# A change to a kernel

A Trainium2 kernel in raw Bass. Each change is traced through the code before it is run; then its result is given, and at the end why.

## The inputs

From the reference program:

~~~python
D_MODEL = 1024
BATCH = 1
SEQ = 512
DEPTH = 1
MIX_WIDTH = D_MODEL
SB_WIDTH = D_MODEL // 2
SB_HEADS = 8
SB_HEAD_DIM = SB_WIDTH // SB_HEADS
POOL_WIDTH = MIX_WIDTH - SB_WIDTH
POOL_WINDOWS = (2, 4, 8, 16)
POOL_GROUPS = len(POOL_WINDOWS)
POOL_GROUP_DIM = POOL_WIDTH // POOL_GROUPS
IN_WIDTH = 3 * SB_WIDTH + POOL_WIDTH
D_FF = -(-8 * D_MODEL // (3 * 256)) * 256
Q_BLOCK = 128
N_MOD = 6
EPS = 1e-6
CHUNK = 64
SSD_EXPAND = 2
SSD_INNER = SSD_EXPAND * D_MODEL
SSD_HEAD_DIM = 64
SSD_HEADS = SSD_INNER // SSD_HEAD_DIM
SSD_GROUPS = 4
SSD_HPG = SSD_HEADS // SSD_GROUPS
SSD_STATE = 128
SSD_CONV = 4
SSD_XBC = SSD_INNER + 2 * SSD_GROUPS * SSD_STATE
SCONV_DIM = D_MODEL
SCONV_K = 3
FFN_HIDDEN = ((8 * D_MODEL + 767) // 768) * 256
IN_SIZES = (SSD_INNER, SSD_XBC, SSD_HEADS, SCONV_DIM, SCONV_DIM, SCONV_DIM, D_MODEL, D_MODEL)
IN_DIM = sum(IN_SIZES)
IN_SPLITS = tuple(int(v) for v in np.cumsum(IN_SIZES)[:-1])
_drawn_inputs = setup_inputs
def setup_inputs(seed=0):
    out = dict(first_inputs(seed))
    for name, value in second_inputs(seed + 1).items():
        if name != "x":
            out[name + "_2"] = value
    return out
def setup_inputs(seed=0):
    import zlib
    import numpy as np
    out = dict(_drawn_inputs(seed))
    spreads = {}
    factors = {'b_cond': 2.863, 'ssd_conv_b_2': 8.0, 'ssd_norm_w_2': 2.842, 'norm_ffn_w_2': 2.799}
    for name, (base, spread) in spreads.items():
        noise = np.random.default_rng([zlib.crc32(name.encode()), seed]).standard_normal(out[name].shape)
        drawn = base * np.exp(spread * noise) if base else spread * noise
        out[name] = __import__('jax').numpy.asarray(drawn.astype(out[name].dtype))
    for name, factor in factors.items():
        out[name] = (out[name] * factor).astype(out[name].dtype)
    return out
~~~

## The kernel

This version passes the check below. Parts that the changes do not touch are left out, as marked.

~~~python
from contextlib import ExitStack
import concourse.bass as bass
from concourse import mybir
F32 = mybir.dt.float32
F32R = mybir.dt.float32r
ALU = mybir.AluOpType
ACT = mybir.ActivationFunctionType
P = 128
T = 512
D = 1024
KT = D // P
FT = 2816 // P
NCH = T // P
EPS = 1e-6
RING = 4
R0 = 4
LEAD = 3
HEADS = 8
# ... lines 19 to 26 left out
QKVU = ["q0", "k0", "v0", "q1", "k1", "v1", "u0", "q2", "k2", "v2", "u1", "q3", "k3", "v3", "u2", "u3"]
EARLY = 4
BETWEEN = [("v1",), ("u0",), ("q2", "k2"), ("v2", "u1"), ("q3", "k3"), ("v3",), ("u2",), ("u3",)]
def nth(kind, p):
# ... lines 31 to 38 stand in the diff
U_GU2, U_DN2, U_END = 212, 256, 288
STEPS = 2 * KT
BESIDE = {0: ("sc", 2), 1: ("sc", 3), 2: ("sc", 4), 3: ("bc", 1), 4: ("sc", 5), 5: ("sc", 6), 6: ("sc", 7), 7: ("bc", 2),
          8: ("pj", 0), 9: ("pj", 1), 10: ("pj", 2), 11: ("bc", 3), 12: ("pj", 3), 13: ("pj", 4), 14: ("pj", 5), 15: ("pj", 6)}
PARTS_OF = {"sc": ("c", "x", "b"), "bc": ("B", "C"), "pj": ("gb", "pj")}
def beside(kind, m):
    return [(part, m) for part in PARTS_OF[kind]]
def mixer_units():
    order = beside("bc", 0) + beside("sc", 0) + beside("sc", 1)
# ... lines 48 to 65 left out
HL_WO = KT + JOINTS * (KT - len(POOL_L))
# ... lines 67 to 86 left out
C, NC = {}, 0
for _n, _k in _CONS:
    C[_n] = NC
    NC += _k
def hybrid_blocks(nc, w8, w22, wcond, wdt, wpool, vecs, cons, atts, sels, xin, out):
# ... lines 92 to 94 left out
    def sem(name):
        return ctx.enter_context(nc.semaphore(name))
    with ctx:
        con = sb("con", [P, NC])
# ... lines 99 to 104 left out
        acum_rows = nc.dram_tensor("acum_rows", (32, T), F32, kind="Internal").ap()
        raw = sb("raw", [P, RING, 1024])
        whi = sb("whi", [P, RING, 1024], F32R)
        wlo = sb("wlo", [P, RING, 1024], F32R)
# ... lines 109 to 116 left out
        gffn = sb("gffn", [P, KT])
        halves = sb("halves", [P, 32])
        def region(build):
            with ExitStack() as s:
                return build(lambda name, shape, dt=F32, stack=s: sb(name, shape, dt, stack))
        def phase_a(a):
# ... lines 123 to 127 left out
            t.update(h1l=a("h1l", [P, KT, T], F32R), mixh=a("mixh", [P, KT, T], F32R),
                     mixl=a("mixl", [P, KT, T], F32R), cond=a("cond", [P, RING, 1024]), macc=a("macc", [P, 2, 1024]),
# ... lines 130 to 133 left out
            t.update(qh=a("qh", [P, 2, T], F32R), kh=a("kh", [P, 2, T], F32R), vT=a("vT", [P, T]), vtok=a("vtok", [P, 2, NCH, P]),
                     pw=a("pw", [P, NZ]),
                     padA=a("padA", [P, 16 + T]), padB=a("padB", [P, 16 + T]), padC=a("padC", [P, 16 + T]),
                     pooled=a("pooled", [P, T]), wp=a("wp", [P, 4, P]))
# ... lines 138 to 153 left out
        mix2, h2h, h2l, fh1, fl1, hth, sqx, sg1, ff1, wdtr = region(phase_f)
# ... lines 155 to 166 left out
        def phase_e(a):
# ... lines 168 to 186 left out
                     cbm=a("cbm", [P, NCH, P]))
            t.update(btok=a("btok", [P, NCH, P]), atg=a("atg", [32, T]),
                     xr=a("xr", [P, 2, 3 + T]), cx=a("cx", [P, 2, T]), th=a("th", [P, T]), xs=a("xs", [P, 2, T]),
# ... lines 190 to 200 stand in the diff
        raw_in = [sem(f"raw_in{j}") for j in range(RING)]
        cond_in = [sem(f"cond_in{j}") for j in range(RING)]
        s_vec, s_con, s_att, s_wp, s_wdt, s_out, out_ready = map(
            sem, ("s_vec", "s_con", "s_att", "s_wp", "s_wdt", "s_out", "out_ready"))
        s_x = [sem(f"s_x{e}") for e in range(2)]
        s_keep, s_back, wd_zero, dtt_ready, dtr_done = map(sem, ("s_keep", "s_back", "wd_zero", "dtt_ready", "dtr_done"))
        hi_ready, lo_ready, unit_used, cond_used = map(sem, ("hi_ready", "lo_ready", "unit_used", "cond_used"))
# ... lines 208 to 214 stand in the diff
        ht_ready, hs_ready, hh_ready, hl_ready, hl_pool, upd_ready, res_ready = map(
            sem, ("ht_ready", "hs_ready", "hh_ready", "hl_ready", "hl_pool", "upd_ready", "res_ready"))
        qkvu_ready, vtr_done, vtok_ready = map(sem, ("qkvu_ready", "vtr_done", "vtok_ready"))
        qkl_ready = sem("qkl_ready")
        late_ready, z_done, az_ready, e_ready, l_ready, sp_ready, sph_ready, spl_ready = map(
            sem, ("late_ready", "z_done", "az_ready", "e_ready", "l_ready", "sp_ready", "sph_ready", "spl_ready"))
        mask_done, cum_done, w_ready, pv_done, mixh_ready, mixl_ready = map(
            sem, ("mask_done", "cum_done", "w_ready", "pv_done", "mixh_ready", "mixl_ready"))
        pad_zero, pstep, pooled_ready, pooly_done, poolh_ready, pooll_ready = map(
            sem, ("pad_zero", "pstep", "pooled_ready", "pooly_done", "poolh_ready", "pooll_ready"))
        gs_ready, us_ready = map(sem, ("gs_ready", "us_ready"))
        mix_ready, sg_ready, ff_ready, fh_ready, fl_ready = map(
            sem, ("mix_ready", "sg_ready", "ff_ready", "fh_ready", "fl_ready"))
        c_ready, pr_ready, cstep, cv_ready, vh_ready, vl_ready, sgb_ready, mrg_ready = map(
            sem, ("c_ready", "pr_ready", "cstep", "cv_ready", "vh_ready", "vl_ready", "sgb_ready", "mrg_ready"))
        xr_ready, tap, conv_ready, bc_ready, dt_done, dt_v, dt_a, acum_done, atok_ready = map(
            sem, ("xr_ready", "tap", "conv_ready", "bc_ready", "dt_done", "dt_v", "dt_a", "acum_done", "atok_ready"))
        cb_done, btr_done, rows_done, rows_ready, cbm_ready, btok_ready = map(
            sem, ("cb_done", "btr_done", "rows_done", "rows_ready", "cbm_ready", "btok_ready"))
# ... lines 234 to 245 left out
        def con_(name, lo=0, n=P, rows=P):
            return con[0:rows, C[name] + lo:C[name] + lo + n]
# ... lines 248 to 278 left out
        def _(sp):
# ... lines 280 to 308 left out
            sp.dma_start(con[:, :], cons[:, :]).then_inc(s_con, 16)
            def load_in(u):
                kind, p = QKVU[u]
                load_unit(u, u % RING, w8_at(4 * int(p) + "qkvu".index(kind)))
# ... lines 313 to 315 left out
                load_scale(0, i)
            load_in(0)
            load_in(1)
# ... lines 319 to 327 stand in the diff
            for u in range(RING, 2 * RING):
                load_in(u)
            for j in range(RING):
                load_cond(16 + j)
            for h in range(HEADS - 1):
# ... lines 333 to 342 left out
            sp.dma_start(wdtr[:, :, :], wdt[:, :, :]).then_inc(s_wdt, 16)
            down(U_DN1, 0)
            def load_rows(s):
# ... lines 346 to 348 left out
                rows = acum_rows[2 * s:2 * s + 2, :].unsqueeze(0).broadcast_to([P, 2, T])
# ... lines 350 to 411 left out
        def _(pe):
            def banks(taken, nb=4):
                n = len(taken)
                def wait(i, j):
                    it, pos = (i, j - nb) if j >= nb else (i - 1, j - nb + n)
                    s, base = taken[pos]
                    each = sum(r[0] is s for r in taken)
# ... lines 419 to 424 left out
            def unit(u, j, oh, ol, k0, n, bank, first=True, last=True, each=None, order=None, late=False):
                pe.wait_ge(hi_ready, u + 1)
                for i, k in enumerate(order or range(n - late)):
                    if each is not None:
                        pe.wait_ge(*each(k))
                    w = slice(k * P, (k + 1) * P)
                    pe.matmul(bank, whi[:, j, w], oh[:, k0 + k, :], start=first and i == 0, stop=False)
                    pe.matmul(bank, whi[:, j, w], ol[:, k0 + k, :], start=False, stop=False)
                pe.wait_ge(lo_ready, u + 1)
                for i, k in enumerate(order or range(n - late)):
                    mm = pe.matmul(bank, wlo[:, j, k * P:(k + 1) * P], oh[:, k0 + k, :], start=False,
                                   stop=last and i == n - 1)
                if late:
                    pe.wait_ge(*each(n - 1))
                    mm = strip(j, oh, ol, k0, n - 1, bank, slice(0, T), False, last)
                mm.then_inc(unit_used, 1)
# ... lines 441 to 462 left out
            def mod_sum(m):
                pe.wait_ge(cond_used, KT * m + KT)
                if m == 2:
                    pe.wait_ge(mod_ready, 3)
                for k in range(KT):
                    mm = pe.matmul(PR[:, 3, KT * m + k:KT * m + k + 1], macc[:, m % 2, k * P:(k + 1) * P],
                                   con_("ones", 0, 1), start=True, stop=True)
                mm.then_inc(msum_done, 1)
            def mod_part(m, ks, used):
                pe.wait_ge(cond_used, used)
                for k in ks:
                    mm = pe.matmul(PR[:, 3, KT * m + k:KT * m + k + 1], macc[:, m, k * P:(k + 1) * P], con_("ones", 0, 1),
                                   start=False, stop=True, skip_group_check=True)
                mm.then_inc(msum_done, 1)
            def early(u, part, other, k, start=False, stop=False):
                return pe.matmul(in_bank(u), part[:, u, k * P:(k + 1) * P], other[:, k, :], start=start, stop=stop)
            def early_pair(ks, between=None):
                for u in range(2):
                    pe.wait_ge(hi_ready, u + 1)
                    for k in ks:
                        if u == 0:
                            pe.wait_ge(*xa_high(k))
                        early(u, whi, mixh, k, start=k == 0)
                pe.wait_ge(lo_ready, 1)
                for k in ks:
                    early(0, wlo, mixh, k)
                for k in ks:
                    pe.wait_ge(xa_low, k + 1)
                    early(1, whi, mixl, k)
                    early(0, whi, mixl, k, stop=k == KT - 1)
                if between is not None:
                    between()
# ... lines 495 to 523 stand in the diff
            pe.wait_ge(s_con, 16)
# ... lines 525 to 535 stand in the diff
                elif u < EARLY + 3:
                    pe.wait_ge(qkl_ready, 2)
                else:
                    pe.wait_ge(qkvu_ready, u - 1)
                    if QKVU[u - 2][0] in "qk":
                        pe.wait_ge(qkl_ready, lows(u - 2))
                if u == EARLY:
                    first_whole(u)
                else:
                    unit(u, u % RING, h1h, h1l, 0, KT, in_bank(u))
            def first_whole(u):
# ... lines 547 to 553 stand in the diff
                for k in range(KT):
                    pe.matmul(in_bank(u), wlo[:, u % RING, k * P:(k + 1) * P], h1h[:, k, :], start=False, stop=False)
                for k in range(KT):
                    pe.wait_ge(hl_ready, k + 1)
                    mm = pe.matmul(in_bank(u), whi[:, u % RING, k * P:(k + 1) * P], h1l[:, k, :], start=False,
                                   stop=k == KT - 1)
                mm.then_inc(unit_used, 1)
            def v_turn(p):
                pe.wait_ge(qkvu_ready, EARLY if p == 0 else nth("v", p) + 1)
                if p >= 1:
                    pe.wait_ge(vtok_ready, p)
                if p >= 2:
                    pe.wait_ge(pooll_ready, p - 1)
# ... lines 567 to 605 left out
            def pool_map(g):
# ... lines 607 to 610 left out
                if g >= 2:
                    pe.wait_ge(pooll_ready, g)
                pe.matmul(PR[:, 2, :], wp[:, g, :], pooled[:, :], start=True, stop=True).then_inc(pooly_done, 1)
# ... lines 614 to 616 left out
            for h in range(HEADS):
# ... lines 618 to 627 left out
                    pool_map(h // 2 - 1)
                if h in (2, 4, 6):
                    mod_sum(1 + h // 2)
# ... lines 631 to 647 stand in the diff
                    pe.wait_ge(mix_ready, R0 + 4 * e + j + 1)
                    if e == 0:
                        pe.wait_ge(lo_ready, u + 1)
# ... lines 651 to 656 left out
                    mm.then_inc(half_done if e == 0 else unit_used, 1)
# ... lines 658 to 680 left out
            def gate_up(first, first_u, hh, hl, ready, gate_taken, up_taken):
                wait = banks([gate_taken, up_taken] * 2)
                with pe.Fori(first, FT // 2) as i:
                    for j in range(4):
                        wait(i, j)
                        unit(4 * i + (first_u + j), j, hh, hl, 0, KT, PR[:, j, :],
                             each=ready if j == 0 else None)
# ... lines 688 to 705 left out
            for e, c in enumerate(HALF):
                for j, (k0, nk) in enumerate(DOWN_K):
# ... lines 708 to 713 left out
                    if e == 1:
                        mm.then_inc(unit_used, 1)
# ... lines 716 to 719 left out
            def mixed(name, oh=None, ol=None, k0=0, each=None):
# ... lines 721 to 726 left out
                unit(u, u % RING, h3h if oh is None else oh, h3l if ol is None else ol, k0, KT, bank(name),
                     first=kind != "A1", last=kind != "A0", each=each)
            def first_units():
                pe.wait_ge(dt_v, 1)
# ... lines 731 to 739 stand in the diff
                            if e == 0 and k == 0:
                                pe.wait_ge(lo_ready, U_SC + j + 1)
                            mm = strip(j, h3h, h3l, 0, k, PR[:, j, :], c, k == 0, k == KT - 1)
                            if e == 1 and k == KT - 1:
                                mm.then_inc(unit_used, 1)
                    if e == 0:
                        x_sum(3)
                        pe.wait_ge(lo_ready, U_SC + 4)
                    for k in range(KT):
                        mm = strip(3, h3h, h3l, 0, k, PR[:, 3, :], c, k == 0, k == KT - 1)
# ... lines 750 to 758 stand in the diff
                for n, m in enumerate(("upto", "after", "ones")):
                    mm = pe.matmul(AX[:, 1, n * P:(n + 1) * P], con_(m), da[:, :, :].rearrange("p c h -> p (c h)"),
                                   start=True, stop=True)
                mm.then_inc(acum_done, 1)
                for c in range(NCH):
                    mm = pe.matmul(AX[0:32, 0, c * P:(c + 1) * P], da[:, c, :], con_("upto"), start=True, stop=True,
                                   skip_group_check=True)
# ... lines 766 to 870 left out
            for j in range(4):
                wait(0, j)
                unit(U_GU2 + j, j, h4h, h4l, 0, KT, PR[:, j, :],
                     each=(lambda k: (hl_ready, HL_WO + k + 1)) if j == 0 else None, late=j == 0)
# ... lines 875 to 906 left out
        def _(act):
            def hi(i, per, c):
                j = c % RING
                if not isinstance(i, int) or per * i + c >= RING:
                    act.wait_ge(unit_used, per * i + (c - RING + 1))
                act.wait_ge(raw_in[j], (per // RING * 16) * i + 16 * (c // RING + 1))
                act.activation(whi[:, j, :], raw[:, j, :], ACT.Copy).then_inc(hi_ready, 1)
# ... lines 914 to 934 left out
            def x_squares(q, ks):
                for k in ks:
                    if k == 0 and q >= 1:
                        act.wait_ge(sqx_done, q)
                    act.wait_ge(res_ready, KT * q + k + 1)
                    act.activation(sqx[:, k, :], x[:, k, HALF[q % 2]], ACT.Square).then_inc(sqx_ready, 1)
            def split_half(q, hh, ks, shift=None):
                for k in ks:
                    act.wait_ge(ht_ready, KT + KT * q + k + 1)
                    h, dst = hth[:, k % RING, :], hh[:, k, HALF[q % 2]]
                    if shift is None:
                        ins = act.activation(dst, h, ACT.Copy)
                    elif k in POOL_L:
                        act.activation(h, h, ACT.Identity, bias=shift(k)).then_inc(hs_ready, 1)
                        act.wait_ge(hs_ready, len(POOL_L) * q + POOL_L.index(k) + 1)
                        ins = act.activation(dst, h, ACT.Copy)
                    else:
                        ins = act.activation(dst, h, ACT.Identity, bias=shift(k))
                    ins.then_inc(hh_ready, 1)
            def h1_high(k):
                act.wait_ge(xa_full, k + 1)
                act.activation(h1h[:, k, :], xn[:, k, :], ACT.Identity, bias=mod[:, k:k + 1]).then_inc(h1_ready, 1)
# ... lines 957 to 969 left out
            hi(0, 4, 0)
            xa(2)
            hi(0, 4, 1)
# ... lines 973 to 991 stand in the diff
                if kind == 0:
                    if p >= 2:
                        act.wait_ge(z_done, 4 * p - 4)
                    ins = act.activation(qh[:, p % 2, :], PR[:, u % 2, :], ACT.Copy, scale=0.125)
# ... lines 996 to 1007 left out
                ins.then_inc(qkvu_ready, 1)
# ... lines 1009 to 1039 left out
            def pool_high(g):
                act.wait_ge(pooly_done, g + 1)
                act.activation(mixh[:, 4 + g, :], PR[:, 2, :], ACT.Copy, scale=vec_("pool_scale", g)).then_inc(
                    poolh_ready, 1)
            def pair_high(p):
                act.wait_ge(pv_done, 2 * p + 2)
                act.activation(mixh[:, p, :], AX[:, 3, :], ACT.Copy).then_inc(mixh_ready, 1)
            act.wait_ge(bias_ready, 2)
            act.activation(kh[:, 0, :], PR[:, 1, :], ACT.Identity, bias=bias[:, 1:2]).then_inc(qkvu_ready, 1)
# ... lines 1049 to 1054 stand in the diff
            act.activation(late[:, :, :], att[:, :, :], ACT.Copy).then_inc(late_ready, 1)
            hi(0, 4, 6)
            in_step(4)
            for h in range(HEADS):
# ... lines 1059 to 1076 left out
            def keep(slot, v, bank, dst, c):
                act.wait_ge(vacc, v)
                act.activation(sq[:, slot, 0:c.stop - c.start], bank[:, c], ACT.Square).then_inc(msq_ready, 1)
                act.activation(dst[:, c], bank[:, c], ACT.Copy).then_inc(mix_ready, 1)
            def out_piece(n):
                m, c = PIECES_OUT[n]
                act.wait_ge(*((half_done, n - 3) if 4 <= n < KT else (unit_used, U_OUT + m + 1)))
                keep(n % 2, V_OUT + max(n - 1, 0), PR[:, m % 4, :], mix1[:, m, :], c)
            def shift1(k):
# ... lines 1086 to 1090 left out
            for n in range(4, KT):
                out_piece(n)
            mix_rms(0)
            out_piece(8)
            hi(0, 4, U_GU1)
# ... lines 1096 to 1107 stand in the diff
            mix_rms(1)
            split_half(0, h2h, (4, 5, 6, 7), shift1)
            x_squares(1, range(KT))
            x_rms(1)
            split_half(1, h2h, range(KT), shift1)
            def feed_forward(n, first_u, sg, ff, fh):
                def pair(i, early=False):
                    for b in range(2):
                        hi(i, 4, first_u + 2 * b + LEAD + (early and b == 0))
                        if n == 1:
                            act.wait_ge(unit_used, 4 * i + (first_u + 2 * b + 1))
# ... lines 1119 to 1125 left out
                        act.activation(tile(fh, 2 * i + b), ff[:, b, :], ACT.Copy).then_inc(fh_ready, 1)
                if n == 1:
                    pair(0, early=True)
# ... lines 1129 to 1137 stand in the diff
                act.wait_ge(*((half_done, 5) if n == KT - 1 else (unit_used, U_DN1 + 4 * m + 4)))
                keep(n % 2, V_DN1 + n - 1, PR[:, (0, 1, 2)[n - 6], :], mix2[:, m, :], c)
            with act.Fori(0, KT // 2 - 1) as i:
                for b in range(2):
                    for j in range(4):
                        hi(i, 8, U_DN1 + 4 * b + j + LEAD)
                    act.wait_ge(unit_used, 8 * i + (U_DN1 + 4 * b + 4))
# ... lines 1145 to 1149 left out
            down_piece(7)
            mix_rms(2)
            hi(0, 4, U_SC)
            x_squares(2, (0, 1))
# ... lines 1154 to 1162 stand in the diff
            hi(0, 4, U_SC + 3)
            split_half(2, h3h, range(3, KT))
            x_squares(3, range(KT))
            x_rms(3)
            split_half(3, h3h, range(KT))
            def ahead(name):
                if AT[name] >= U_SC + 4:
                    hi(0, 4, AT[name] + LEAD)
                act.wait_ge(unit_used, AT[name] + 1)
            def taken(name):
# ... lines 1173 to 1176 left out
                act.activation(xr[:, n % 2, 3:], bank(name), ACT.Copy).then_inc(xr_ready, 1)
# ... lines 1178 to 1182 left out
            def part(name):
# ... lines 1184 to 1189 left out
                if kind == "c":
                    if m >= 2:
                        act.wait_ge(pr_ready, m - 1)
                    act.activation(cb[:, m % 2, :], bank(name), ACT.Copy).then_inc(c_ready, 1)
                elif kind == "b":
                    act.wait_ge(cv_ready, m + 1)
                    act.activation(vh[:, m, :], cv[:, m % 2, :], ACT.Copy).then_inc(vh_ready, 1)
                elif kind == "gb":
                    if m >= 2:
                        act.wait_ge(mrg_ready, m - 1)
                    act.activation(sgb[:, m % 2, :], bank(name), ACT.Sigmoid).then_inc(sgb_ready, 1)
            def v_square(s):
                act.wait_ge(yv_ready, s + 1)
                act.wait_ge(vacc, V_SSD - 1 + s)
# ... lines 1204 to 1210 stand in the diff
            hi(0, 4, U_SC + 5)
            part(("c", 0))
            hi(0, 4, U_SC + 6)
# ... lines 1214 to 1216 left out
            act.activation(ea[:, :], vec[:, V["a_log"]:V["a_log"] + 32], ACT.Exp).then_inc(dt_a, 1)
            act.preload_act_table_set("natural_log_exp_and_others")
            act.wait_ge(dt_v, 4)
            act.activation(dte[:, :, :], dte[:, :, :], ACT.Exp).then_inc(dt_a, 1)
            act.wait_ge(dt_a, 3)
            act.activation(dte[:, :, :], dte[:, :, :], ACT.Ln, bias=1.0).then_inc(dt_a, 1)
# ... lines 1223 to 1321 left out
        def _(dve):
# ... lines 1323 to 1325 left out
            def half_h(q, scale, shift, hh, hl, beside=lambda k: None):
# ... lines 1327 to 1348 left out
            def half_x(q, mix, gate, beside=lambda k: None):
                c = HALF[q % 2]
                dve.wait_ge(r_ready, 2 * q + 2)
                def residual(k):
                    dve.wait_ge(upd_ready, KT * q + k + 1)
                    dve.tensor_tensor(x[:, k, c], x[:, k, c], step_half(q, k), ALU.add).then_inc(res_ready, 1)
                for k in range(KT):
                    if k >= 2:
                        dve.wait_ge(res_ready, KT * q + k - 1)
                    dve.scalar_tensor_tensor(step_half(q, k), mix[:, k, c], gate[:, k:k + 1], r_half(q), ALU.mult,
                                             ALU.mult).then_inc(upd_ready, 1)
                    if k > 0:
                        residual(k - 1)
                    beside(k)
                residual(KT - 1)
            def mod_unit(at):
                j, (m, k) = at % RING, divmod(at, KT) if at >= 2 * KT else (0, at - KT)
                dve.wait_ge(cond_in[j], 16 * (at // RING + 1))
                if k == 0:
                    if m >= 2:
                        dve.wait_ge(msum_done, max(m, 3))
                    ins = dve.tensor_scalar(macc[:, m % 2, :], cond[:, j, :], cvec[:, k:k + 1], None, ALU.mult)
                else:
                    dve.wait_ge(cond_used, at)
                    ins = dve.scalar_tensor_tensor(macc[:, m % 2, :], cond[:, j, :], cvec[:, k:k + 1],
                                                   macc[:, m % 2, :], ALU.mult, ALU.add)
                ins.then_inc(cond_used, 1)
            def mod_scale(e, i):
# ... lines 1377 to 1381 left out
                for a in range(2):
                    part, k = cond[:, j, 512 * a:512 * a + 512], 2 * i + a
# ... lines 1384 to 1390 left out
            def scale(e):
                c = slice(4 * e, 4 * e + 4)
                dve.wait_ge(msum_done, e + 1)
                dve.scalar_tensor_tensor(amix[:, c], PR[:, 3, KT + 4 * e:KT + 4 * e + 4], 1.0, cols("g_mix_pre", 4 * e, 4),
                                         ALU.add, ALU.mult).then_inc(mod_ready, 1)
            def norm_x(k):
                dve.tensor_tensor(xn[:, k, :], x[:, k, :], AX[:, 1, :], ALU.mult).then_inc(ht_ready, 1)
# ... lines 1398 to 1404 left out
            def h1_lower(k):
                dve.wait_ge(h1_ready, k + 1)
                dve.scalar_tensor_tensor(h1l[:, k, :], xn[:, k, :], mod[:, k:k + 1], h1h[:, k, :], ALU.add,
                                         ALU.subtract).then_inc(hl_ready, 1)
# ... lines 1409 to 1422 left out
            xa(3)
            for k in range(4):
                xa_lower(k)
# ... lines 1426 to 1434 stand in the diff
                xa_lower(k)
            for n in range(1, KT):
                mod_unit(KT + n)
            dve.wait_ge(msum_done, 3)
            dve.tensor_scalar(mod[:, 0:KT], PR[:, 3, 0:KT], 1.0, None, ALU.mult).then_inc(mod_ready, 1)
# ... lines 1440 to 1467 stand in the diff
            def mask(h):
                for n, (_, _, blocks) in enumerate(PARTS):
                    dve.wait_ge(z_done, 2 * h + n + 1)
# ... lines 1471 to 1491 left out
            def pooling(g):
                dve.wait_ge(qkvu_ready, nth("u", g) + 1)
                src = padA
                for s in range(g + 1):
                    dst, w = (padB, padC)[s % 2], 1 << s
                    pool_step(dve.tensor_tensor(dst[:, 16:], src[:, 16:], src[:, 16 - w:16 - w + T], ALU.add))
                    dve.wait_ge(pstep, counts["pool"])
                    src = dst
                if g >= 1:
                    dve.wait_ge(pooly_done, g)
                pool_step(dve.scalar_tensor_tensor(pooled[:, :], src[:, 16:], 1.0 / (2 << g), padA[:, 16:], ALU.mult,
                                                   ALU.subtract))
                pool_step(dve.tensor_tensor(pfix[:, :], src[:, 16:32], con_("inv", 16 * g, 16), ALU.mult))
                dve.wait_ge(pstep, counts["pool"])
                dve.tensor_tensor(pooled[:, 0:16], pfix[:, :], padA[:, 16:32], ALU.subtract).then_inc(pooled_ready, 1)
# ... lines 1507 to 1510 left out
            def pair_low(p):
                dve.wait_ge(mixh_ready, p + 1)
                dve.tensor_tensor(mixl[:, p, :], AX[:, 3, :], mixh[:, p, :], ALU.subtract).then_inc(mixl_ready, 1)
            def qk_low(kind, p):
                u = nth(kind, p)
                dve.wait_ge(qkvu_ready, u + 1)
# ... lines 1517 to 1519 left out
                dve.scalar_tensor_tensor(dst[:, p % 2, :], in_bank(u), 0.125 if kind == "q" else 1.0, src[:, p % 2, :],
                                         ALU.mult, ALU.subtract).then_inc(qkl_ready, 1)
            for h in range(HEADS):
# ... lines 1523 to 1525 left out
                if h in (2, 4, 6):
                    pair_low(h // 2 - 1)
                if h == 7:
# ... lines 1529 to 1544 stand in the diff
                dve.wait_ge(msq_ready, per * i + (first + c + 1))
                dve.wait_ge(vacc, per * i + (v0 + c))
                dve.tensor_tensor(ssum[:, :], ssum[:, :], sq[:, slot, :], ALU.add).then_inc(vacc, 1)
# ... lines 1548 to 1552 left out
            def out_piece(n):
                add_piece(PIECES_OUT, n, 0, V_OUT)
# ... lines 1555 to 1561 left out
            dve.tensor_tensor(gffn[:, :], mod[:, 40:48], cols("g_ffn_post"), ALU.mult).then_inc(mod_ready, 1)
            for n in range(4, KT):
                out_piece(n)
# ... lines 1565 to 1572 stand in the diff
                done = FT * (n - 1)
                with dve.Fori(0, FT // 2) as i:
                    for b in range(2):
                        if n == 1:
                            dve.wait_ge(sg_ready, 2 * i + (R0 + done + b + 1))
                            dve.wait_ge(unit_used, 4 * i + (first_u + 2 * b + 2))
                            dve.tensor_tensor(ff[:, b, :], sg[:, b, :], PR[:, 2 * b + 1, :], ALU.mult).then_inc(ff_ready, 1)
                        else:
                            dve.wait_ge(unit_used, 4 * i + (first_u + 2 * b + 1))
# ... lines 1582 to 1584 left out
                            dve.wait_ge(unit_used, 4 * i + (first_u + 2 * b + 2))
# ... lines 1586 to 1588 left out
                            dve.tensor_tensor(ff[:, b, :], ff[:, b, :], sg[:, b, :], ALU.mult).then_inc(ff_ready, 1)
                        dve.wait_ge(fh_ready, 2 * i + (done + b + 1))
                        dve.tensor_tensor(tile(fl, 2 * i + b), ff[:, b, :], tile(fh, 2 * i + b), ALU.subtract).then_inc(
# ... lines 1592 to 1602 stand in the diff
            with dve.Fori(0, KT // 2 - 1) as i:
                for b in range(2):
                    accumulate(i, 2, b, b, N_OUT, V_DN1)
# ... lines 1606 to 1612 stand in the diff
            dve.memset(pr[:, :, 0:2], 0.0).then_inc(pad_zero, 1)
            dve.wait_ge(dt_done, 1)
            dve.memset(xr[:, :, 0:3], 0.0).then_inc(pad_zero, 1)
            dve.wait_ge(pad_zero, 5)
            def conv4(name):
# ... lines 1618 to 1621 left out
                if n >= 2 and CONVS[n - 2][0] != "xs":
                    dve.wait_ge(bc_ready, sum(c[0] != "xs" for c in CONVS[:n - 1]))
                dve.tensor_scalar(cx[:, n % 2, :], xr[:, n % 2, 0:T], vec_("conv_w", chan), vec_("conv_b", chan), ALU.mult,
                                  ALU.add).then_inc(tap, 1)
                for k in (1, 2, 3):
                    dve.wait_ge(tap, 3 * n + k)
                    dve.scalar_tensor_tensor(cx[:, n % 2, :], xr[:, n % 2, k:k + T], vec_("conv_w", chan + 24 * k),
                                             cx[:, n % 2, :], ALU.mult, ALU.add).then_inc(tap if k < 3 else conv_ready, 1)
            def part(name):
# ... lines 1631 to 1713 left out
                dve.scalar_tensor_tensor(xs[:, s % 2, :], th[:, :], 1.0, cx[:, CONVS.index(("xs", s)) % 2, :], ALU.add,
                                         ALU.mult).then_inc(xs_ready, 1)
# ... lines 1716 to 1811 left out
def kernel(**inputs):
# ... lines 1813 to 1822 left out
    z, xs, b_, c_ = (tiles(w2[:, s:s + n]) for s, n in ((0, 2048), (2048, 2048), (4096, 512), (4608, 512)))
# ... lines 1824 to 1868 left out
~~~

## The check

Each version is built for the chip and then run in the instruction-level simulator with its race detector on. The run must end, and the outputs must be finite and agree with the reference within bounds. A version can fail by a data race, a semaphore race, a deadlock, NaN or inf, wrong values, a read of memory that it has not written, or a refusal by the build. The simulator fills memory that was never written with NaN and refuses most reads of bytes that still belong to an earlier tile.

## Change 1, to the kernel above

~~~diff
--- before.py
+++ after.py
@@ -31,8 +31,8 @@
     return QKVU.index(f"{kind}{p}")
 def lows(u):
     return sum(name[0] in "qk" for name in QKVU[:u + 1])
-OUT_K = (0, 1, 2, 4, 5, 6, 7, 3)
-SUMS_OUT = {(1, 7): (0, 1), (2, 2): (2,), (2, 5): (3,), (2, 7): (4,), (3, 0): (5,), (3, 1): (6,), (3, 2): (7,)}
+OUT_K = (0, 1, 2, 4, 5, 6, 3, 7)
+SUMS_OUT = {(1, 7): (0, 1), (2, 2): (2,), (2, 4): (3,), (2, 5): (4,), (2, 6): (5,), (2, 7): (6,), (3, 0): (7,)}
 SUMS_GU1 = {6: (0,), 7: (1, 2)}
 U_IN, U_OUT, U_GU1, U_DN1 = 0, 16, 24, 68
 U_SC, U_WO = 100, 204
@@ -190,11 +190,11 @@
                      xdt=a("xdt", [P, NCH, P]), xde=a("xde", [P, 3, P]), seg=a("seg", [P, 2, NCH, P]),
                      st=a("st", [P, 3, P]))
             with ExitStack() as s:
-                t.update(wdth=a("wdth", [P, 32 * KT + 96], F32R, s), wdtl=a("wdtl", [P, 32 * KT + 96], F32R, s))
+                t.update(wdt2=a("wdt2", [P, 64 * KT + 64], F32R, s), twice=a("twice", [P, 32], F32, s))
             t.update(eab=a("eab", [P, T]), yb=a("yb", [P, T]), gz=a("gz", [P, T]), abc_b=a("abc_b", [P, 2, T]))
             return t.values()
         (x_re, h3h, h3l, yh, vh, vl, cb, pr, cv, yl, yy, mh, ml, sga, ta, sgb, dt, dte, da, dta, ea, atok, toend, dec, cbm,
-         btok, atg, xr, cx, th, xs, xdt, xde, seg, st, wdth, wdtl, eab, yb, gz, abc_b) = region(phase_e)
+         btok, atg, xr, cx, th, xs, xdt, xde, seg, st, wdt2, twice, eab, yb, gz, abc_b) = region(phase_e)
         PR = ctx.enter_context(nc.psum_tensor("PR", [P, 4, T], F32))
         AX = ctx.enter_context(nc.psum_tensor("AX", [P, 4, T], F32))
         AXf = AX[:, :, :].rearrange("p a b -> p (a b)")
@@ -208,7 +208,7 @@
         cvec_ready, mod_ready, msum_done, shift_ready, bias_ready, scale_step = map(
             sem, ("cvec_ready", "mod_ready", "msum_done", "shift_ready", "bias_ready", "scale_step"))
         xa_scalar, xa_vector, xa_low, xa_full, h1_ready = map(sem, ("xa_scalar", "xa_vector", "xa_low", "xa_full", "h1_ready"))
-        bias_rows, rows_taken, bias_done, q_whole = map(sem, ("bias_rows", "rows_taken", "bias_done", "q_whole"))
+        rows_taken, bias_done, q_whole = map(sem, ("rows_taken", "bias_done", "q_whole"))
         sq_ready, sq_used, ss_ready, ln_ready, r_ready = map(sem, ("sq_ready", "sq_used", "ss_ready", "ln_ready", "r_ready"))
         msq_ready, vacc = map(sem, ("msq_ready", "vacc"))
         half_done, sqx_ready, sqx_done = map(sem, ("half_done", "sqx_ready", "sqx_done"))
@@ -319,9 +319,8 @@
             for i in range(4):
                 load_scale(1, i)
             load_in(2)
+            load_in(3)
             for n in range(KT):
-                if n == 4:
-                    load_in(3)
                 load_cond(KT + n, n)
             sp.dma_start(att[:, :, :], atts[:, :, :]).then_inc(s_att, 16)
             sp.dma_start(wp[:, :, :], wpool[:, :, :]).then_inc(s_wp, 16)
@@ -495,29 +494,28 @@
                 pe.wait_ge(lo_ready, 2)
                 for k in ks:
                     early(1, wlo, mixh, k, stop=k == KT - 1)
-            def early_unit(u, between=None):
+            def early_unit(u, ks, between=None):
                 pe.wait_ge(hi_ready, u + 1)
-                for k in range(KT):
+                for k in ks:
                     early(u, whi, mixh, k, start=k == 0)
                     early(u, whi, mixl, k)
                 if between is not None:
                     between()
                 pe.wait_ge(lo_ready, u + 1)
+                for k in ks:
+                    early(u, wlo, mixh, k, stop=k == KT - 1)
+            def shift_rows(u):
+                pe.wait_ge(shift_ready, 2)
                 for k in range(KT):
-                    early(u, wlo, mixh, k, stop=k == KT - 1)
-            def shift_rows():
-                pe.wait_ge(shift_ready, 2)
-                for u in (0, 2):
-                    for k in range(KT):
-                        for part in (whi, wlo):
-                            mm = pe.matmul(AX[0:2, 3, u * P:(u + 2) * P], shifts[:, k, :], part[:, u:u + 2, k * P:(k + 1) * P],
-                                           start=k == 0 and part is whi, stop=k == KT - 1 and part is wlo,
-                                           skip_group_check=True)
-                    mm.then_inc(unit_used, 2)
-            def shift_columns():
-                pe.wait_ge(rows_taken, 1)
-                for u in range(EARLY):
-                    mm = pe.matmul(AX[:, 0, u:u + 1], pooled[0:2, u * P:(u + 1) * P], con_("ones", 0, 1, rows=2), start=True,
+                    for part in (whi, wlo):
+                        mm = pe.matmul(AX[0:2, 3 - u // 2 * 2, 0:2 * P], shifts[:, k, :], part[:, u:u + 2, k * P:(k + 1) * P],
+                                       start=k == 0 and part is whi, stop=k == KT - 1 and part is wlo,
+                                       skip_group_check=True)
+                mm.then_inc(unit_used, 2)
+            def shift_columns(u):
+                pe.wait_ge(rows_taken, u // 2 + 1)
+                for n in (u, u + 1):
+                    mm = pe.matmul(AX[:, u // 2 * 3, n:n + 1], pooled[0:2, n * P:(n + 1) * P], con_("ones", 0, 1, rows=2), start=True,
                                    stop=True, skip_group_check=True)
                 mm.then_inc(bias_done, 1)
             pe.wait_ge(s_vec, 16)
@@ -525,11 +523,15 @@
             pe.matmul(PR[:, 3, 0:16], con_("ident"), vec[:, V["b_cond"]:V["b_cond"] + 16], start=True, stop=True)
             sumsq(range(KT))
             mod_part(1, range(4), 4)
-            early_pair(range(4), between=lambda: mod_part(1, range(4, KT), 8))
+            early_pair(range(4))
+            early_unit(2, range(4))
+            early_unit(3, range(4), between=lambda: mod_part(1, range(4, KT), 8))
             early_pair(range(4, KT))
-            early_unit(2)
-            early_unit(3, between=lambda: mod_part(0, range(KT), 16))
-            shift_rows()
+            early_unit(2, range(4, KT))
+            early_unit(3, range(4, KT), between=lambda: mod_part(0, range(KT), 16))
+            shift_rows(0)
+            shift_rows(2)
+            shift_columns(0)
             def in_unit(u):
                 if u == EARLY:
                     pe.wait_ge(mod_ready, 3)
@@ -547,7 +549,7 @@
                 pe.wait_ge(hi_ready, u + 1)
                 for k in range(KT):
                     if k == 4:
-                        shift_columns()
+                        shift_columns(2)
                     pe.wait_ge(h1_ready, k + 1)
                     pe.matmul(in_bank(u), whi[:, u % RING, k * P:(k + 1) * P], h1h[:, k, :], start=k == 0, stop=False)
                 pe.wait_ge(lo_ready, u + 1)
@@ -631,17 +633,29 @@
                 values(h)
                 if h == 6:
                     pool_map(2)
-            mod_sum(5)
             pool_map(3)
-            for m in range(4):
-                if m == 0:
-                    pe.wait_ge(qkvu_ready, 16)
+            def out_first():
+                pe.wait_ge(qkvu_ready, 16)
+                pe.wait_ge(hi_ready, U_OUT + 1)
+                for i, k in enumerate(OUT_K):
+                    pe.wait_ge(*((mixl_ready, k + 1) if k < 4 else (pooll_ready, k - 3)))
+                    pe.matmul(PR[:, 0, :], whi[:, 0, k * P:(k + 1) * P], mixh[:, k, :], start=i == 0, stop=False)
+                    pe.matmul(PR[:, 0, :], whi[:, 0, k * P:(k + 1) * P], mixl[:, k, :], start=False, stop=False)
+                    if i == 5:
+                        pe.wait_ge(lo_ready, U_OUT + 1)
+                        for k2 in OUT_K[:6]:
+                            pe.matmul(PR[:, 0, :], wlo[:, 0, k2 * P:(k2 + 1) * P], mixh[:, k2, :], start=False, stop=False)
+                for i, k in enumerate(OUT_K[6:]):
+                    mm = pe.matmul(PR[:, 0, :], wlo[:, 0, k * P:(k + 1) * P], mixh[:, k, :], start=False, stop=i == 1)
+                mm.then_inc(unit_used, 1)
+            out_first()
+            for m in range(1, 4):
                 if m == 2:
+                    mod_sum(5)
                     pe.wait_ge(pooll_ready, 4)
                 if m == 3:
                     pe.wait_ge(mod_ready, 4)
-                unit(U_OUT + m, m, mixh, mixl, 0, KT, PR[:, m, :], order=OUT_K,
-                     each=(lambda k: (mixl_ready, k + 1) if k < 4 else (pooll_ready, k - 3)) if m == 0 else None)
+                unit(U_OUT + m, m, mixh, mixl, 0, KT, PR[:, m, :], order=OUT_K)
             for e, c in enumerate(HALF):
                 for j in range(4):
                     u = U_OUT + 4 + j
@@ -731,9 +745,9 @@
                 for e, c in enumerate(HALF):
                     for k in range(KT):
                         pe.wait_ge(*h_low(2 + e, k))
-                        for n, (hx, wx) in enumerate(((h3h, wdth), (h3l, wdth), (h3h, wdtl))):
-                            mm = pe.matmul(AX[:, 1, c], wx[:, 32 * k:32 * k + P], hx[:, k, c], start=k == 0 and n == 0,
-                                           stop=k == KT - 1 and n == 2)
+                        for n, hx in enumerate((h3h, h3l)):
+                            mm = pe.matmul(AX[:, 1, c], wdt2[:, 64 * k:64 * k + P], hx[:, k, c], start=k == 0 and n == 0,
+                                           stop=k == KT - 1 and n == 1)
                         if e == 1 and k == KT - 1:
                             mm.then_inc(dt_done, 1)
                         for j in range(3):
@@ -750,9 +764,10 @@
                 mm.then_inc(unit_used, 1)
             def dt_turn():
                 pe.wait_ge(dtt_ready, 1)
+                pe.wait_ge(wd_zero, 3)
                 for c in range(NCH):
-                    mm = pe.transpose(AX[:, 0, 32 * c:32 * c + 32], sgb[0:32, 0, c * P:(c + 1) * P],
-                                      con_("ident", 0, 32, rows=32))
+                    mm = pe.matmul(AX[:, 0, 32 * c:32 * c + 32], sgb[0:64, 0, c * P:(c + 1) * P], twice[0:64, :],
+                                   start=True, stop=True)
                 mm.then_inc(dtr_done, 1)
             def dt_running():
                 pe.wait_ge(dt_v, 6)
@@ -973,19 +988,19 @@
             for k in range(4):
                 xa_whole(k)
             hi(0, 4, 2)
+            hi(0, 4, 3)
             act.wait_ge(mod_ready, 2)
             for k in range(4, KT):
                 xa(k)
             for k in range(4, KT):
                 xa_whole(k)
-            hi(0, 4, 3)
             act.wait_ge(mod_ready, 3)
             act.activation(shifts[:, :, 0], mod[:, 0:KT], ACT.Copy).then_inc(shift_ready, 1)
-            for k in range(3):
+            for k in range(6):
                 h1_high(k)
             hi(0, 4, 4)
-            for k in range(3, KT):
-                h1_high(k)
+            h1_high(6)
+            h1_high(7)
             def in_result(u):
                 p, kind = int(QKVU[u][1]), "qkvu".index(QKVU[u][0])
                 act.wait_ge(unit_used, u + 1)
@@ -1049,6 +1064,7 @@
             for p in range(2):
                 act.wait_ge(q_whole, p + 1)
                 act.activation(qh[:, p, :], pw[:, p * T:(p + 1) * T], ACT.Copy).then_inc(qkvu_ready, 1)
+            act.wait_ge(bias_ready, 4)
             act.activation(vT[:, :], PR[:, 2, :], ACT.Identity, bias=bias[:, 2:3]).then_inc(qkvu_ready, 1)
             hi(0, 4, 5)
             act.wait_ge(s_att, 16)
@@ -1096,12 +1112,12 @@
             x_squares(0, (0, 1, 2))
             out_piece(9)
             hi(0, 4, U_GU1 + 1)
-            x_squares(0, (3, 4, 5))
-            out_piece(10)
-            x_squares(0, (6, 7))
+            x_squares(0, range(3, KT))
             hi(0, 4, U_GU1 + 2)
             x_rms(0)
-            split_half(0, h2h, (0, 1), shift1)
+            split_half(0, h2h, (0,), shift1)
+            out_piece(10)
+            split_half(0, h2h, (1,), shift1)
             out_piece(11)
             split_half(0, h2h, (2, 3), shift1)
             hi(0, 4, U_GU1 + 3)
@@ -1129,9 +1145,10 @@
                 with act.Fori(1 if n == 1 else 0, FT // 2) as i:
                     pair(i)
             feed_forward(1, U_GU1, sg1, ff1, fh1)
-            act.wait_ge(wd_zero, 2)
+            act.wait_ge(wd_zero, 1)
             act.wait_ge(s_wdt, 16)
-            act.activation(wdth[:, 0:32 * KT], wdtr[:, :, :].rearrange("p a b -> p (a b)"), ACT.Copy).then_inc(dt_a, 1)
+            wdt_high = wdt2[:, 0:64 * KT].rearrange("p (k n) -> p k n", k=KT)[:, :, 0:32]
+            act.activation(wdt_high, wdtr[:, :, :], ACT.Copy).then_inc(dt_a, 1)
             act.preload_act_table_set("natural_log_exp_and_others")
             def down_piece(n):
                 m, c = PIECES_DN[n]
@@ -1154,9 +1171,8 @@
             hi(0, 4, U_SC + 1)
             x_squares(2, (2, 3, 4))
             hi(0, 4, U_SC + 2)
-            x_squares(2, (5,))
+            x_squares(2, (5, 6, 7))
             down_piece(8)
-            x_squares(2, (6, 7))
             x_rms(2)
             mix_rms(3)
             split_half(2, h3h, (0, 1, 2))
@@ -1204,7 +1220,7 @@
                 act.activation(sq[:, s % 2, :], yy[:, s, :], ACT.Square).then_inc(vsq_ready, 1)
             act.wait_ge(pad_zero, 5)
             act.wait_ge(dt_done, 1)
-            act.activation(sgb[0:32, 0, :], AX[0:32, 1, :], ACT.Copy).then_inc(dtt_ready, 1)
+            act.activation(sgb[0:64, 0, :], AX[0:64, 1, :], ACT.Copy).then_inc(dtt_ready, 1)
             taken(("B", 0))
             hi(0, 4, U_SC + 4)
             taken(("C", 0))
@@ -1426,9 +1442,10 @@
             for i in range(4):
                 mod_scale(1, i)
             dve.wait_ge(s_x[1], 16)
-            for k in range(4, KT):
+            norm_x(4)
+            scale(1)
+            for k in range(5, KT):
                 norm_x(k)
-            scale(1)
             dve.wait_ge(mod_ready, 2)
             mod_unit(KT)
             for k in range(4, KT):
@@ -1440,28 +1457,37 @@
             dve.wait_ge(shift_ready, 1)
             dve.wait_ge(mod_ready, 3)
             dve.tensor_tensor(shifts[:, :, 1], mod[:, 0:KT], shifts[:, :, 0], ALU.subtract).then_inc(shift_ready, 1)
-            for k in range(3):
-                h1_lower(k)
-            dve.wait_ge(unit_used, EARLY)
-            dve.tensor_copy(pooled[0:2, :], AX[0:2, 3, :]).then_inc(rows_taken, 1)
-            for k in range(3, 6):
-                h1_lower(k)
-            dve.wait_ge(bias_done, 1)
-            dve.tensor_copy(bias[:, 0:EARLY], AX[:, 0, 0:EARLY]).then_inc(bias_ready, 1)
-            dve.tensor_scalar(bias[:, 4:6], AX[:, 0, 0:EARLY:3], 0.125, None, ALU.mult).then_inc(bias_ready, 1)
-            dve.wait_ge(bias_ready, 2)
+            def rows(u):
+                dve.wait_ge(unit_used, u + 2)
+                dve.tensor_copy(pooled[0:2, u * P:(u + 2) * P], AX[0:2, 3 - u // 2 * 2, 0:2 * P]).then_inc(rows_taken, 1)
+            def columns(u):
+                q = 4 + u // 2
+                dve.wait_ge(bias_done, u // 2 + 1)
+                dve.tensor_copy(bias[:, u:u + 2], AX[:, u // 2 * 3, u:u + 2]).then_inc(bias_ready, 1)
+                dve.tensor_scalar(bias[:, q:q + 1], AX[:, u // 2 * 3, 3 * (u // 2):3 * (u // 2) + 1], 0.125, None, ALU.mult).then_inc(
+                    bias_ready, 1)
+                dve.wait_ge(bias_ready, u + 2)
             def whole_q(p):
                 dve.tensor_scalar(pw[:, p * T:(p + 1) * T], in_bank(3 * p), 0.125, bias[:, 4 + p:5 + p], ALU.mult,
                                   ALU.add).then_inc(q_whole, 1)
             def whole_q_low(p):
                 dve.wait_ge(qkvu_ready, p + 2)
                 dve.tensor_tensor(ql[:, p, :], pw[:, p * T:(p + 1) * T], qh[:, p, :], ALU.subtract).then_inc(qkl_ready, 1)
+            for k in range(3):
+                h1_lower(k)
+            rows(0)
+            h1_lower(3)
+            h1_lower(4)
+            rows(2)
+            h1_lower(5)
+            columns(0)
             whole_q(0)
             h1_lower(6)
             h1_lower(7)
             dve.wait_ge(qkvu_ready, 1)
             dve.scalar_tensor_tensor(kl[:, 0, :], PR[:, 1, :], bias[:, 1:2], kh[:, 0, :], ALU.add,
                                      ALU.subtract).then_inc(qkl_ready, 1)
+            columns(2)
             whole_q(1)
             whole_q_low(0)
             whole_q_low(1)
@@ -1529,16 +1555,22 @@
                     pool_low(2)
                 if h in (2, 4):
                     pooling(h // 2 - 1)
+                if h == HEADS - 1:
+                    break
                 for n in range(16 + 4 * h, 20 + 4 * h):
                     if n == 18 + 4 * h and h in (2, 4):
                         qk_low("q", h // 2 + 1)
                     mod_unit(n)
                 if h in (0, 2, 4):
                     qk_low("k", h // 2 + 1)
-                if h in (6, 7):
-                    pooling(h - 4)
+                if h == 6:
+                    pooling(2)
+            pooling(3)
+            mod_unit(44)
             pair_low(3)
             pool_low(3)
+            for n in range(45, 48):
+                mod_unit(n)
             dve.wait_ge(msum_done, 7)
             dve.tensor_tensor(mod[:, 16:48], PR[:, 3, 16:48], cols("b_cond", 16, 32), ALU.add).then_inc(mod_ready, 1)
             def accumulate(i, per, c, slot, first, v0):
@@ -1565,8 +1597,7 @@
             dve.wait_ge(mod_ready, 7)
             h_1 = (lambda k: affn[:, k:k + 1], lambda k: mod[:, 24 + k:25 + k], h2h, h2l)
             half_x(0, mix1, gmix, lambda k: out_piece({2: 8, 4: 9}[k]) if k in (2, 4) else None)
-            out_piece(10)
-            half_h(0, *h_1, lambda k: out_piece(11) if k == 1 else None)
+            half_h(0, *h_1, lambda k: out_piece(10 + k) if k < 2 else None)
             half_x(1, mix1, gmix)
             half_h(1, *h_1)
             def feed_forward(n, first_u, sg, ff, fh, fl):
@@ -1592,11 +1623,13 @@
                             fl_ready, 1)
             feed_forward(1, U_GU1, sg1, ff1, fh1, fl1)
             dve.wait_ge(unit_used, U_DN1)
-            dve.memset(wdth[:, 32 * KT:].bitcast(F32), 0.0).then_inc(wd_zero, 1)
-            dve.memset(wdtl[:, 32 * KT:].bitcast(F32), 0.0).then_inc(wd_zero, 1)
+            dve.memset(wdt2[:, 64 * KT:].bitcast(F32), 0.0).then_inc(wd_zero, 1)
+            for e in range(2):
+                dve.tensor_copy(twice[32 * e:32 * e + 32, :], con[32 * e:32 * e + 32, C["ident"] + 32 * e:C["ident"] + 32 * e + 32]
+                                ).then_inc(wd_zero, 1)
             dve.wait_ge(dt_a, 1)
-            dve.tensor_tensor(wdtl[:, 0:32 * KT], wdtr[:, :, :].rearrange("p a b -> p (a b)"), wdth[:, 0:32 * KT],
-                              ALU.subtract).then_inc(dt_v, 1)
+            wdt_parts = wdt2[:, 0:64 * KT].rearrange("p (k n) -> p k n", k=KT)
+            dve.tensor_tensor(wdt_parts[:, :, 32:64], wdtr[:, :, :], wdt_parts[:, :, 0:32], ALU.subtract).then_inc(dt_v, 1)
             def down_piece(n):
                 add_piece(PIECES_DN, n, N_OUT, V_DN1)
             dve.memset(ssum[:, :], 0.0).then_inc(vacc, 1)
@@ -1606,7 +1639,8 @@
             down_piece(6)
             down_piece(7)
             h_2 = (lambda k: cols("norm_mix_w_2", k, 1), None, h3h, h3l)
-            half_x(2, mix2, gffn, lambda k: down_piece(8) if k == 6 else None)
+            half_x(2, mix2, gffn)
+            down_piece(8)
             half_h(2, *h_2)
             half_x(3, mix2, gffn)
             half_h(3, *h_2)
~~~

### Trace

1. The diff, in order.
   - `OUT_K`, `SUMS_OUT`: order of the out-projection k tiles, and places of the square sums.
   - Phase E region: `wdth`/`wdtl` become `wdt2` [P,576] and `twice` [P,32].
   - `bias_rows` semaphore dropped.
   - SP: `load_in(3)` goes ahead of the cond loads.
   - PE: `early_unit(u, ks)`, `shift_rows(u)` in AX banks 3 and 1, `shift_columns(u)` in AX banks 0 and 3, a new early order.
   - PE: `out_first()`; `mod_sum(5)` moves to m == 2.
   - PE: dt matmuls read `wdt2`; `dt_turn` becomes a matmul with `twice`.
   - ACT: `hi(0,4,3)` earlier, six `h1_high` before `hi(0,4,4)`, a `bias_ready` 4 wait, squares and pieces reordered, new wdt copy, `sgb[0:64]`.
   - DVE: `scale(1)` earlier, `rows`/`columns`, a `break` at h = 7, pieces reordered, `wdt2`/`twice` writes.

2. Early order: can PE, ACT and DVE block each other? PE issues `early_pair(range(4))`, then `early_unit(2, range(4))`, which needs `hi_ready` 3 and `lo_ready` 3, then unit 3, which needs `hi_ready` 4, then `mod_part(1, range(4, KT), 8)`. That sum gives `msum_done` 2, needed by `scale(1)`, hence `mod_ready` 2. ACT now issues `hi(0, 4, 2)` and `hi(0, 4, 3)` before `act.wait_ge(mod_ready, 2)`, and both are below RING, so no `unit_used` wait applies. SP puts `load_in(3)` before the cond loads. `norm_x(4)` before `scale(1)` needs only `s_x[1]` and data already there. The engine that makes `lo_ready` is left out, so its order is not checkable; the printed lines show no cycle.

3. Are the split early groups numerically whole? `start=k == 0` occurs only in the first pass and `stop=k == KT - 1` only in the second. Each unit adds hi·hi, hi·lo and lo·hi for k 0–3, then 4–7. `mixl` 0–3 is covered by `pe.wait_ge(xa_low, k + 1)` in the preceding pair, and 4–7 likewise. The Trainium skill's PSUM page says a first matmul clears the written bits of its whole bank, so units need separate banks. `in_bank` is left out, but four groups with `mod_part` into PR bank 3 between them need banks other than PR 3; PR 0, 1 and 2 are used by the printed readers for units 0, 1 and 2.

4. Shift rows. u = 0: bank 3 - 0 = 3; u = 2: bank 3 - 1*2 = 1, columns 0:256, on partitions 0:2. Bank 1 held the factor read by `norm_x`. Is it still read? `shift_ready` reaches 2 only after ACT's copy and DVE's subtract, the latter later in DVE's queue order than the last `norm_x`, and ACT and DVE queues are strict FIFO. Bank 1 is then free of those readers. While PE writes bank 1, DVE reads bank 3 in `rows(0)`, after `unit_used` 2: no collision.

5. Shift columns. u = 0 waits `rows_taken` 1 and writes AX[:,0,0:2]. u = 2 waits `rows_taken` 2 and writes AX[:,3,2:4]; `rows(0)`, the reader of bank 3, has finished. `columns(0)` reads bank 0, sets bias 0:2 and bias 4 from column 0; `columns(2)` reads AX[:,3,2:4] and sets bias 5 from column 3. These are the values that the former `0:EARLY:3` slice gave. `bias_ready` goes 2, then 4; the ACT waits of 2 (for `kh`) and 4 (for `vT`) match.

6. Does this stretch deadlock? PE in `first_whole` waits `rows_taken` 2 at k = 4. DVE reaches `rows(2)` after `h1_lower(4)`, needing `h1_ready` 5; ACT makes six before `hi(0, 4, 4)`, which needs `unit_used` 1, given by `shift_rows(0)`. `columns(0)` needs `bias_done` 1, from `shift_columns(0)`, which needs only `rows(0)`. `kl` needs `qkvu_ready` 1, from `kh` after `bias_ready` 2. `columns(2)` follows with `bias_done` 2. `whole_q(1)` then releases ACT's second `q_whole` wait. `first_whole` needs `hl_ready` 8, incremented before `kl`. No cycle.

7. Could unit 4 share bank 1 with `rows(2)`? `in_bank(4)` is left out. Units 5 and 6 wait on readers of PR 1 and PR 0, and unit 4 waits `mod_ready` 3, the read of PR bank 3, which points to PR 3. The reuse of bank 3 is safe for later attention writes as `v_turn(0)` waits `qkvu_ready` 4, after `bias_ready` 4.

8. `out_first`. Order 0,1,2,4,5,6,3,7; at i = 5 the lo pass covers those six, and the tail covers 3 and 7 with stop on the last. Every k has its `mixl_ready` or `pooll_ready` wait, so m = 1 may go without. `pool_map(3)` still precedes. DVE: `pooling(3)` needs `pooly_done` 3, from h = 6; `mod_unit(44)`; `pair_low(3)`; `pool_low(3)`; then 45–47. `mod_sum(5)` waits `cond_used` 48 after m = 1, and nothing of 45–47 needs PE. `msum_done` is 3 + 4 = 7 as DVE expects. m = 3 waits `mod_ready` 4 before taking PR 3.

9. Does anything lose the order that `mod_sum(5)` gave? Earlier, unit 16 completed after that sum, so a write following `unit_used` 17 was ordered after all reads of `macc` and `cond`. Now `unit_used` 17 alone no longer orders ACT's first `keep` into `mix1` and `sq` after `mod_unit(47)`; `keep` also waits for `vacc`, whose first increment is on left-out lines. `cond` and `macc` are phase A tensors, and where `mix1` and `sq` lie is left out. `mix1` is not among the names that `region(phase_f)` returns. This stays an open risk without a printed conflict.

10. `SUMS_OUT` and pieces. Sums 3–6 come at positions 4–7 of unit j = 2, sum 7 at j = 3. ACT reaches `x_squares(0, range(3, KT))` after `out_piece(9)` (`unit_used` 22, the end of j = 1) and `hi` 25 (`unit_used` 22). DVE residuals 4–7 follow its piece 9, and on ACT piece 10 no longer stands between the squares. `hi` 26 needs `unit_used` 23, whose sums are then available. ACT does split 0, piece 10, split 1, piece 11; DVE calls piece 10 beside k = 0 and 11 beside k = 1. The body of `half_h` is left out, but piece 11 beside k = 1 formerly followed ACT's split of tile 1, so a beside call follows its own `ht_ready`. No cycle.

11. Second layer. `x_squares(2, (5, 6, 7))` now needs only `half_x(2)` residuals, which no longer wait on piece 8. ACT's piece 8 follows, needing `unit_used` 100; DVE takes it after `half_x(2)`, before `half_h(2)`. Both orders agree.

12. `wdt2`. Size 576 + 32 = 608 words against 704, within the old bytes. Columns 64k:64k+128 for k = 7 end at 576; the memset fills 512:576. Rows 0–31 give hi·h and rows 32–63 lo·h, both with h3h and h3l. ACT waits `wd_zero` 1, the memset being first on DVE; DVE subtracts after `dt_a` 1, and PE waits `dt_v` 1. All bytes read are written.

13. `twice`. Rows 32e:32e+32 receive the diagonal 32-block of the identity, start quadrants equal. `dt_turn` waits `wd_zero` 3 and `dtt_ready` 1; lhsT `sgb[0:64]` is written by ACT from `AX[0:64, 1]`. The product sums hi and lo rows in FP32. Both operands are SBUF on the same 64 partitions: legal. `twice` shares bytes with `yb`, whose scan results come after `dtr_done`; the writing lines are left out, though y depends on dt.

14. Weighing: no printed line shows a fault. The riskiest new access is the bank 1 use by `shift_rows(2)`, closed by `pe.wait_ge(shift_ready, 2)`. The leading residual danger is a data race from step 9 or a hidden bank choice. The forecast is a pass.

Verdict before the run: it passes the check (chance of passing: 76 in 100).

### Result

The version passed the check.

## Why change 1 passed

A near version failed with a data race:

~~~text
PsumBankConflict: PSUM bank conflict (core 0): PE WRITE(AX) and the earlier DVE READ(AX) both use PSUM bank 4, partitions 0-31, and nothing orders them: the earlier instruction is DVE instruction #59 and engine PE is only synchronized with DVE instructions through #56.
Prior Instruction I-9420 : DVE TensorScalarPtr out=[dt.float32@bias_set+4:[[8, 128], [1, 1]]] in=[dt.float32@AX_set:[[2048, 128], [1, 1]], 0.125] op0=AluOpType.mult reverse0=False op1=AluOpType.bypass reverse1=False apply_transpose=False is_tensor_scalar_addr=False is_scalar_tensor_tensor=False is_tensor_tensor_scan=False negate_second_output=False  update:S[bias_ready]++1
[cut]
~~~

From that version to this one:

~~~diff
--- before.py
+++ after.py
@@ -516,5 +516,5 @@
                 pe.wait_ge(rows_taken, u // 2 + 1)
                 for n in (u, u + 1):
-                    mm = pe.matmul(AX[:, 0, n:n + 1], pooled[0:2, n * P:(n + 1) * P], con_("ones", 0, 1, rows=2), start=True,
+                    mm = pe.matmul(AX[:, u // 2 * 3, n:n + 1], pooled[0:2, n * P:(n + 1) * P], con_("ones", 0, 1, rows=2), start=True,
                                    stop=True, skip_group_check=True)
                 mm.then_inc(bias_done, 1)
@@ -1464,6 +1464,6 @@
                 q = 4 + u // 2
                 dve.wait_ge(bias_done, u // 2 + 1)
-                dve.tensor_copy(bias[:, u:u + 2], AX[:, 0, u:u + 2]).then_inc(bias_ready, 1)
-                dve.tensor_scalar(bias[:, q:q + 1], AX[:, 0, 3 * (u // 2):3 * (u // 2) + 1], 0.125, None, ALU.mult).then_inc(
+                dve.tensor_copy(bias[:, u:u + 2], AX[:, u // 2 * 3, u:u + 2]).then_inc(bias_ready, 1)
+                dve.tensor_scalar(bias[:, q:q + 1], AX[:, u // 2 * 3, 3 * (u // 2):3 * (u // 2) + 1], 0.125, None, ALU.mult).then_inc(
                     bias_ready, 1)
                 dve.wait_ge(bias_ready, u + 2)
~~~

The likeliest place to break is the second set of bias columns. `shift_columns(2)` runs at k == 4 of `first_whole`, after `pe.wait_ge(rows_taken, u // 2 + 1)`, that is `rows_taken` 2. DVE issues `rows(2)`, `h1_lower(5)`, `columns(0)` in that order, so this wait says nothing about the two reads in `columns(0)`.

The near version wrote columns 2 and 3 to `AX[:, 0, n:n + 1]`, the bank those reads use. Its message names a PE write of AX, PSUM bank 4, and a DVE multiply by 0.125 from AX column 0 into `bias+4`: the `tensor_scalar` of `columns(0)`. The message does not name the PE instruction; the only PE write that the repair moves to another bank is that of `shift_columns(2)`, and the repaired version passed, so it is that write. DVE #59 against #56 fits `rows(2)` as #56, with `h1_lower(5)` and the copy between.

Here `AX[:, u // 2 * 3, n:n + 1]` sends the second pair to AX bank 3. Its DVE reader there, `rows(0)`, precedes `rows(2)`, so `rows_taken` 2 covers it. `columns(2)` then reads bank 3 after `bias_done` 2. Before the change, one `shift_columns` call wrote all four columns before a single `bias_done`.

The rule comes from the message and the PSUM page of the Trainium skill: different columns of one bank and quadrant still collide.

The trace in hindsight. The forecast was right. Step 5 decided it: second pair in bank 3, whose reader `rows(0)` has finished. It did not state that `rows_taken` 2 leaves `columns(0)` unordered, and step 14 instead ranked "the bank 1 use by `shift_rows(2)`" as riskiest.

Step 3 is false in "PR 0, 1 and 2 are used by the printed readers for units 0, 1 and 2": the printed readers name PR 1 and PR 2, while unit 0 is read through `in_bank(3 * p)`, whose body is left out.

Steps 2, 3, 7, 9, 10, 11 and 13 rest partly on left-out lines. The pass settles, for the simulator, the bank choice of steps 3 and 7, the `mix1` and `sq` doubt of step 9 and the `twice` and `yb` overlap of step 13. The chip is not run.

To carry over. When one PSUM write-and-read turn is split into two, check that the second write's wait covers the first turn's reads of that bank, or that the second turn uses another bank whose readers the wait does cover.
